# A change to a kernel

A Trainium2 kernel in Tile. Each change is traced through the code before it is run; then its result is given, and at the end why.

## The inputs

From the reference program:

~~~python
D_MODEL = 1024
BATCH = 1
SEQ = 1024
DEPTH = 1
HEAD_DIM = 64
N_ATTN_HEADS = 8
N_GMLP_GROUPS = 8
D_ATTN = N_ATTN_HEADS * HEAD_DIM
D_GMLP = N_GMLP_GROUPS * HEAD_DIM
D_MIX = D_ATTN + D_GMLP
D_IN = 3 * D_ATTN + 2 * D_GMLP
DILATIONS = ((128, 1), (512, 4), (2048, 16))
ROPE_THETA = 500000.0
ROPE_DIM = HEAD_DIM // 4
CHUNK = 128
D_FF = 2816
CONV_WIDTH = 3
D_PLE = 256
LN_EPS = 1e-5
ALPHA = (2.0 * DEPTH) ** 0.25
BETA = (8.0 * DEPTH) ** -0.25
NEG_INF = -1e30
kernel_name = "hybrid_dilated_attn_gmlp_deepnorm_layer"
_first_inputs = setup_inputs
_narrow_inputs = setup_inputs
~~~

The reference program's inputs, by name, type and shape:

~~~text
x: float32 [1, 1024, 1024]
p: float32 [1, 1, 1024, 256]
positions: int32 [1, 1024]
w_in: float32 [1, 1024, 2560]
ln_z_g: float32 [1, 512]
ln_z_b: float32 [1, 512]
w_s: float32 [1, 8, 128, 128]
b_s: float32 [1, 8, 128]
w_o: float32 [1, 1024, 1024]
ln1_g: float32 [1, 1024]
ln1_b: float32 [1, 1024]
w_ff_a: float32 [1, 1024, 2816]
w_ff_b: float32 [1, 1024, 2816]
conv_w: float32 [1, 3, 2816]
conv_b: float32 [1, 2816]
w_ff_down: float32 [1, 2816, 1024]
ln2_g: float32 [1, 1024]
ln2_b: float32 [1, 1024]
w_ple_gate: float32 [1, 1024, 1024]
b_ple_gate: float32 [1, 1024]
w_ple_in: float32 [1, 256, 1024]
ln3_g: float32 [1, 1024]
ln3_b: float32 [1, 1024]
~~~

## The kernel

This version passes the check below. Parts that the changes do not touch are left out, as marked.

~~~python
import collections
import math
from contextlib import ExitStack
import concourse.bass as bass
import concourse.tile as tile
from concourse import mybir
from concourse._compat import with_exitstack
import concourse._compat as _compat
def _warn_once_fixed(msg, *args, **kwargs):
    kwargs.pop("level", None)
    pass
_compat.warn_once_per_call_stack = _warn_once_fixed
_compat.log.warn_once_per_call_stack = _warn_once_fixed
try:
    import concourse.bass as _b
    _b.log.warn_once_per_call_stack = _warn_once_fixed
except Exception:
    pass
F32 = mybir.dt.float32
F32R = mybir.dt.float32r
I32 = mybir.dt.int32
AF = mybir.ActivationFunctionType
OP = mybir.AluOpType
PSUM = bass.MemoryType.PSUM
DRAM = bass.MemoryType.DRAM
S = 1024
DM = 1024
NT = S // 128
KB = DM // 128
H = 8
DH = 64
DFF = 2816
NF = DFF // 128
NG = NF // 2
DPLE = 256
ALPHA = 2.0 ** 0.25
EPS = 1e-5
NEG = -1e30
INV_FREQ = [1.0, 0.1939227432012558, 0.03760603070259094, 0.007292664609849453,
            0.0014142135623842478, 0.00027424818836152554, 5.3182957344688475e-05,
            1.0313385246263351e-05]
MAGIC = 12582912.0
TWO_PI = (6.28125, 0.0019350051879882812, 3.0199159819567e-07)
PI_CLAMP = 3.1415925
@with_exitstack
def hybrid_layer(ctx, tc, x, xT, pT, pos, w_in, ln_z_g, ln_z_b, w_sT, b_sT, w_o,
# ... lines 47 to 49 left out
    PE, ACT, DVE, POOL, SP = nc.tensor, nc.scalar, nc.vector, nc.gpsimd, nc.sync
    ctx.enter_context(tc.manual_schedule())
    consts = ctx.enter_context(tc.tile_pool(name="consts", bufs=1))
    pool = ctx.enter_context(tc.tile_pool(name="pool", bufs=1))
    small = ctx.enter_context(tc.tile_pool(name="small", bufs=2))
    dram = ctx.enter_context(tc.tile_pool(name="dram", bufs=1, space=DRAM))
    def big(shape, dt, name):
        return pool.tile(shape, dt, name=name, tag="L", bufs=3)
    def page(shape, dt, name):
        return pool.tile(shape, dt, name=name, tag="pg", bufs=24)
    def wpage(shape, dt, name):
        return pool.tile(shape, dt, name=name, tag="w", bufs=12)
    def rawpage(shape):
        return pool.tile(shape, F32, name="raw", tag="raw", bufs=2)
    psR = ctx.enter_context(tc.tile_pool(name="psR", bufs=1, space=PSUM, side="right"))
    psL, n_t, n_d = [], [0], [0]
    def psum_left(name):
        close_psum()
        cm = tc.tile_pool(name=name, bufs=2, space=PSUM)
        psL.extend([cm.__enter__(), cm])
    def close_psum():
        if psL:
            psL[1].__exit__(None, None, None)
            psL.clear()
    def ps1(tag):
        if tag == "T":
            tag = ("D1", "B", "B")[n_t[0] % 3]
            n_t[0] += 1
        if tag == "P":
            return psL[0].tile([128, 512], F32, name=tag, tag=tag, bufs=4)
        if tag in ("S", "O"):
            return psL[0].tile([128, 512], F32, name=tag, tag=tag, bufs=2)
        return psR.tile([128, 512], F32, name=tag, tag=tag, bufs=2 if tag == "B" else 1)
    def psA(name):
        return psL[0].tile([128, 1024], F32, name=name, tag="A", bufs=2)
    def psB(name):
        return ps1("B")
    def psD(name):
        n_d[0] += 1
        return ps1(f"D{(n_d[0] + 1) % 2}")
    def copy(eng, dst, src):
        if eng is ACT:
            ACT.activation(dst, src, AF.Copy)
        else:
            eng.tensor_copy(dst, src)
    def split(hi, lo, src, hi_eng=ACT, lo_eng=DVE):
        copy(hi_eng, hi, src)
        lo_eng.tensor_tensor(lo, src, hi.bitcast(F32), OP.subtract)
    def load_w(src, shape, name, hi_eng=ACT, lo_eng=POOL, parts=1, alloc=wpage):
        raw = rawpage(shape)
        hi = alloc(shape, F32R, name + "h")
        lo = alloc(shape, F32R, name + "l")
        n = shape[1] // parts
        for q in range(parts):
            SP.dma_start(raw[:, q * n:(q + 1) * n], src[:, q * n:(q + 1) * n])
        for q in range(parts):
            sl = slice(q * n, (q + 1) * n)
            split(hi[:, sl], lo[:, sl], raw[:, sl], hi_eng, lo_eng)
        return hi, lo
    def mm3(ps, sh, sl, mh, ml, first, last, chain=False):
        PE.matmul(ps, sh, mh, start=first, stop=False, skip_group_check=chain)
        PE.matmul(ps, sh, ml, start=False, stop=False, skip_group_check=chain)
        PE.matmul(ps, sl, mh, start=False, stop=last, skip_group_check=chain)
    def bcast(dst, vec, n, eng=SP):
        eng.dma_start(dst, bass.AP(tensor=vec.tensor, offset=vec.offset, ap=[[0, 128], [1, n]]))
        return dst
    ctx.callback(close_psum)
    psum_left("psA1")
    ident = consts.tile([128, 128], F32, name="ident")
    mask = consts.tile([128, S], F32, name="mask")
    posi = consts.tile([128, NT], I32, name="posi")
    inv = consts.tile([128, 8], F32, name="inv")
    bs = consts.tile([128, H], F32, name="bs")
    cw = consts.tile([128, NF, 4], F32, name="cw")
    warm = wpage([128, 512], mybir.dt.bfloat16, "warm")
    DVE.memset(warm, 0.0)
    neghalf = consts.tile([128, 1], F32, name="neghalf")
    POOL.memset(neghalf, -0.5)
    negone = consts.tile([128, 4], F32, name="negone")
    POOL.memset(negone, -1.0)
    cos_t = consts.tile([128, NT, 8], F32, name="cos_t")
    sin_t = consts.tile([128, NT, 8], F32, name="sin_t")
    def ln_stats(src, n, eps=EPS):
        nch = n // 512
        st = small.tile([128, 2, 6], F32, name="st", bufs=2)
        for c in range(nch):
            DVE.bn_stats(st[:, c, :], src[:, c * 512:(c + 1) * 512])
        return ln_rs(st[:, 0:nch, :], eps)
    def ln_rs(st, eps):
        mv = small.tile([128, 2], F32, name="mv", bufs=3)
        DVE.bn_aggr(mv, st)
        rs = small.tile([128, 1], F32, name="rs", bufs=3)
        POOL.tensor_scalar(rs, mv[:, 1:2], eps, None, op0=OP.add)
        POOL.tensor_tensor(rs, rs, neghalf, OP.pow)
        return mv, rs
    def ln_dve(dst, src, mv, rs, g_bc, b_bc):
        DVE.scalar_tensor_tensor(dst, src, mv[:, 0:1], g_bc, op0=OP.subtract, op1=OP.mult)
        DVE.scalar_tensor_tensor(dst, dst, rs[:, 0:1], b_bc, op0=OP.mult, op1=OP.add)
    def ln_act_pool(dst, src, mv, rs, g_bc, b_bc):
        nb = small.tile([128, 1], F32, name="nb", bufs=2)
        DVE.scalar_tensor_tensor(nb, mv[:, 0:1], -1.0, rs, op0=OP.mult, op1=OP.mult)
        ACT.activation(dst, src, AF.Identity, bias=nb[:, 0:1], scale=rs[:, 0:1])
        POOL.tensor_tensor(dst, dst, g_bc, OP.mult)
        POOL.tensor_tensor(dst, dst, b_bc, OP.add)
    x1acc_d = dram.tile([NT, 128, DM], F32, name="x1acc_d")
    x1_d = dram.tile([NT, 128, DM], F32, name="x1_d")
    hid_d = dram.tile([NG, 128, 7, 512], F32, name="hid_d")
    xh = [[None] * 4 for _ in range(2)]
    xl = [[None] * 4 for _ in range(2)]
    def load_x(kh, tp, parts=1):
        raw = page([128, 4, 256], F32, "xraw")
        xh[kh][tp] = page([128, 4, 256], F32R, "xh")
        xl[kh][tp] = page([128, 4, 256], F32R, "xl")
        st = 4 // parts
        for k in range(0, 4, st):
            SP.dma_start(raw[:, k:k + st, :], xT[kh, tp, :, k:k + st, :])
        for k in range(0, 4, st):
            split(xh[kh][tp][:, k:k + st, :], xl[kh][tp][:, k:k + st, :], raw[:, k:k + st, :])
    def xs(a, k, i):
        return a[k // 4][i // 2][:, k % 4, (i % 2) * 128:(i % 2 + 1) * 128]
    class Loader:
        def __init__(self, srcs, shape, name, lo_eng=POOL):
            self.srcs, self.shape, self.name, self.lo_eng = srcs, shape, name, lo_eng
            self.done = []
        def load(self, n=1):
            for _ in range(n):
                self.done.append(load_w(self.srcs[len(self.done)], self.shape, self.name, lo_eng=self.lo_eng))
        def __getitem__(self, k):
            return self.done[k]
    def group(g, lo_eng=DVE):
        return Loader([w_in[g, s] for s in range(4)], [128, 2, 512], "wi", lo_eng)
    W = []
# ... lines 182 to 205 left out
    for _ in range(10):
        PE.matmul(zt[0][:, 0:512], warm[:, 0:128], warm, start=True, stop=True)
    zbanks = [zt[0][:, 0:512], zt[0][:, 512:1024], zt[1][:, 0:512], zt[1][:, 512:1024],
              psB("zB"), psB("zB2"), psD("zD"), psD("zD2")]
# ... lines 210 to 216 left out
    W = Wu
# ... lines 218 to 220 left out
    def z_norm(i, zz, stats):
        ln_dve(zz, zz, *stats, gbz[:, 0, :], gbz[:, 1, :])
        split(znh[:, i, :], znl[:, i, :], zz)
    for tp in range(4):
# ... lines 225 to 230 left out
        for t in range(2):
            stats = ln_stats(z[:, t, :], 512)
            if z_prev:
                z_norm(*z_prev.pop())
            z_prev.append((2 * tp + t, z[:, t, :], stats))
    z_norm(*z_prev.pop())
    def dense_pair(j, W, pa):
        for k in range(KB):
            mh = W[k // 2][0][:, k % 2, :]
            ml = W[k // 2][1][:, k % 2, :]
            for t in range(2):
                i = 2 * j + t
                mm3(pa[:, t * 512:(t + 1) * 512], xs(xh, k, i), xs(xl, k, i), mh, ml, k == 0, k == KB - 1)
            yield
    def run(gen):
        for _ in gen:
            pass
    u = big([128, NT, 512], F32, "u")
    def gmlp(ch):
        for g in range(H):
            ps = (psB if g % 2 else psD)("gps")[:, 0:256]
            psv = ps.rearrange("p (c d) -> p c d", c=4)
            cs, gs = slice(4 * ch, 4 * ch + 4), slice(g * 64, (g + 1) * 64)
            mm3(psv, wsh[:, g, :], wsl[:, g, :], znh[:, cs, gs], znl[:, cs, gs], True, True)
            uv = u[:, cs, gs]
            DVE.scalar_tensor_tensor(uv, psv, bs[:, g:g + 1], uv, op0=OP.add, op1=OP.mult)
            yield
    gms = {}
    def gm_T(i):
        gt = psB("gt")
        for k in range(4):
            PE.transpose(gt[:, k * 128:(k + 1) * 128], u[:, i, k * 128:(k + 1) * 128], ident)
        gm = page([128, 2, 512], F32R, "gm")
        split(gm[:, 0, :], gm[:, 1, :], gt)
        gms[i] = gm
    def wo_mm(ps, a, hf, WO):
        cs = slice(hf * 512, (hf + 1) * 512)
        for k in range(4):
            mm3(ps, a(0, k), a(1, k), WO[k][0][:, cs], WO[k][1][:, cs], k == 0, k == 3)
    WOL = Loader([w_o[4 + k] for k in range(4)], [128, 1024], "wol", DVE)
    for j in range(4):
# ... lines 272 to 303 left out
    def wo_low(i):
        gm = gms.pop(i)
        xr = page([128, DM], F32, "xr")
        ACT.dma_start(xr, x[i * 128:(i + 1) * 128, :])
        for hf in range(2):
            ps = psD("wops")
            wo_mm(ps, lambda hl, k: gm[:, hl, k * 128:(k + 1) * 128], hf, WOL)
            xsl = xr[:, hf * 512:(hf + 1) * 512]
            DVE.scalar_tensor_tensor(xsl, xsl, ALPHA, ps, op0=OP.mult, op1=OP.add)
        if i > 0:
            ACT.dma_start(x1acc_d[i - 1], xrs.pop(i - 1))
        xrs[i] = xr
    for i in range(NT):
# ... lines 317 to 323 left out
    Wv.load(2)
    ACT.dma_start(x1acc_d[NT - 1], xrs.pop(NT - 1))
    rp = page([128, 3, NT, 8], F32, "rp")
    posf, ang, nn = rp[:, 0, 0, :], rp[:, 1], rp[:, 2]
# ... lines 328 to 330 left out
    for sc in (1024.0, 1.0):
        DVE.tensor_scalar(nn, ang, 1.0 / (2.0 * math.pi * sc), MAGIC, op0=OP.mult, op1=OP.add)
        DVE.tensor_scalar(nn, nn, -MAGIC, None, op0=OP.add)
        for cc in TWO_PI:
            DVE.scalar_tensor_tensor(ang, nn, -cc * sc, ang, op0=OP.mult, op1=OP.add)
    DVE.tensor_scalar(ang, ang, PI_CLAMP, -PI_CLAMP, op0=OP.min, op1=OP.max)
    ACT.activation(sin_t, ang, AF.Sin)
    DVE.tensor_scalar(nn, ang, -1.0, None, op0=OP.mult)
# ... lines 339 to 341 left out
    KE = big([128, 4, S], F32R, "KE")
    KO = big([128, 4, S], F32R, "KO")
    VL = big([128, 4, H, 128], F32R, "VL")
    VP = {}
    def vs(kb):
        if kb < 4:
            return VL[:, kb]
        if kb not in VP:
            VP[kb] = page([128, H, 128], F32R, "VP")
        return VP[kb]
    W = Wv
# ... lines 353 to 363 left out
    def rope(tok, j):
        tv = tok.rearrange("p a (h d) -> p a h d", h=H)
        cb = cos_t[:, 2 * j:2 * j + 2, None, :].to_broadcast([128, 2, H, 8])
        sb = sin_t[:, 2 * j:2 * j + 2, None, :].to_broadcast([128, 2, H, 8])
        r = page([128, 4, 2, H, 8], F32, "rt")
        x1 = tv[:, :, :, 0:8]
        x2 = tv[:, :, :, 8:16]
        POOL.tensor_tensor(r[:, 0], x1, cb, OP.mult)
        POOL.tensor_tensor(r[:, 1], x2, sb, OP.mult)
        POOL.tensor_tensor(r[:, 2], x2, cb, OP.mult)
        POOL.tensor_tensor(r[:, 3], x1, sb, OP.mult)
        POOL.tensor_tensor(x1, r[:, 0], r[:, 1], OP.subtract)
        POOL.tensor_tensor(x2, r[:, 2], r[:, 3], OP.add)
    def tok_T(tok, t, tag="B"):
        kt = ps1(tag)
        for k in range(4):
            PE.transpose(kt[:, k * 128:(k + 1) * 128], tok[:, t, k * 128:(k + 1) * 128], ident)
        return kt.rearrange("p (a b) -> p a b", a=4)
    def k_post(j, tok, t):
        kt = tok_T(tok, t)
        ts = slice((2 * j + t) * 128, (2 * j + t + 1) * 128)
        copy(ACT, KE[0:64, :, ts], kt[0:64])
        copy(ACT, KO[64:128, :, ts], kt[64:128])
        DVE.tensor_tensor(KE[64:128, :, ts], kt[0:64], KE[0:64, :, ts].bitcast(F32), OP.subtract)
        DVE.tensor_tensor(KO[0:64, :, ts], kt[64:128], KO[64:128, :, ts].bitcast(F32), OP.subtract)
    QE, QO, QLE, QLO = {}, {}, {}, {}
    def q_post(j, t):
        tok = q_toks[j]
        if t == 0:
            QE[j] = page([128, 4, 256], F32R, "qe")
            QO[j] = page([128, 4, 256], F32R, "qo")
            QLE[j] = page([128, 4, 256], F32R, "qle")
            QLO[j] = page([128, 4, 256], F32R, "qlo")
        qe, qo, qle, qlo = QE[j], QO[j], QLE[j], QLO[j]
        kt = tok_T(tok, t, "T")
        ts = slice(t * 128, (t + 1) * 128)
        copy(ACT, qe[0:64, :, ts], kt[0:64])
        copy(ACT, qo[64:128, :, ts], kt[64:128])
        copy(ACT, qo[0:64, :, ts], kt[64:128])
        def rest():
            copy(DVE, qe[64:128, :, ts], kt[0:64])
            DVE.tensor_tensor(qle[0:64, :, ts], kt[0:64], qe[0:64, :, ts].bitcast(F32), OP.subtract)
            DVE.tensor_tensor(qlo[64:128, :, ts], kt[64:128], qo[64:128, :, ts].bitcast(F32), OP.subtract)
            copy(POOL, qle[64:128, :, ts], qle[0:64, :, ts].bitcast(F32))
            copy(POOL, qlo[0:64, :, ts], qlo[64:128, :, ts].bitcast(F32))
        return rest
    W = Wk
    Wq = group(0)
    post = None
    for j in range(4):
        pa = psA("kps")
        g = dense_pair(j, W, pa)
        if post is not None:
            for t in range(2):
                for _ in range(5 - 3 * t):
                    next(g)
                k_post(*post, t)
        run(g)
        if j == 1:
            Wq.load(2)
        if j == 3:
            Wq.load(2)
        tok = page([128, 2, 512], F32, "tok")
        ACT.activation(tok.rearrange("p a b -> p (a b)"), pa, AF.Copy)
        rope(tok, j)
        post = (j, tok)
    W = Wq
    q_toks = {}
    def q_dense(j):
        tok = page([128, 2, 512], F32, "tok")
        for t in range(2):
            ps = ps1("O") if j == 1 and t == 1 else ps1("D0")
            i = 2 * j + t
            for k in range(KB):
                mm3(ps, xs(xh, k, i), xs(xl, k, i), W[k // 2][0][:, k % 2, :], W[k // 2][1][:, k % 2, :],
                    k == 0, k == KB - 1)
                if k % 2 == 1 and k < KB - 1:
                    yield
            ACT.activation(tok[:, t, :], ps, AF.Copy, scale=0.125)
            yield
        rope(tok, j)
        q_toks[j] = tok
    pa = psA("qps")
    g = dense_pair(0, W, pa)
    for t in range(2):
        for _ in range(5 - 3 * t):
            next(g)
        k_post(*post, t)
    run(g)
    q_toks[0] = page([128, 2, 512], F32, "tok")
    ACT.activation(q_toks[0].rearrange("p a b -> p (a b)"), pa, AF.Copy, scale=0.125)
    rope(q_toks[0], 0)
    psum_left("psSO")
    WOU = []
    def load_wou():
        for k in range(4):
            raw = rawpage([128, DM])
            hi = wpage([128, DM], F32R, "wouh")
            lo = wpage([128, DM], F32R, "woul")
            WOU.append((hi, lo))
            SP.dma_start(raw, w_o[k])
            if k:
                yield
            for hf in range(2):
                cs = slice(hf * 512, (hf + 1) * 512)
                copy(ACT, hi[:, cs], raw[:, cs])
                yield
                POOL.tensor_tensor(lo[:, cs], raw[:, cs], hi[:, cs].bitcast(F32), OP.subtract)
            if k == 0:
                yield
    unit_state = {}
    dens, rds, rbs = {}, {}, {}
    mixes = {}
    def unit_PV(I, h, m, pt):
        st = unit_state[I, h]
        if m == 0:
            st["o"] = ps1("O")
        o = st["o"]
        if m == 0 and h % 2:
            rb = rbs.pop((I, h // 2))
            for part in range(2):
                PE.transpose(o[:, 256 + part * 128:384 + part * 128], rb[:, part, :], ident)
        for kb in (2 * m, 2 * m + 1):
            full = kb <= 2 * I
            src = (kb - 2 * m) * 256
            osl = o[:, 0:256] if full else o[:, 128:256]
            wd = 256 if full else 128
            v = vs(kb)[:, h, :]
            for hl in range(2):
                PE.matmul(osl, v, pt[:, hl, src:src + wd], start=kb == 0 and hl == 0,
                          stop=kb == 2 * I + 1 and hl == 1)
        if m == I and h % 2 == 0:
            rb = rbs[I, h // 2] = small.tile([128, 2, 128], F32, name="rb", bufs=1)
            copy(POOL, rb.rearrange("p a (b c) -> p a b c", c=64),
                 rds.pop((I, h // 2))[:, :, :, None].to_broadcast([128, 2, 2, 64]))
    def unit_out(I, h):
        st = unit_state.pop((I, h))
        o = st["o"]
        p, odd = divmod(h, 2)
        if h == 0:
            mixes[I] = wpage([128, 4, 256], F32, "mixf")
        r, r2 = (slice(64, 128), slice(0, 64)) if odd else (slice(0, 64), slice(64, 128))
        mix = mixes[I][r, p, :]
        copy(ACT, mix, o[r2, 0:256])
        later.append(lambda: DVE.tensor_tensor(mix, o[r, 0:256], mix, OP.add))
        if odd:
            both = mixes[I][:, p, :]
            later.append(lambda: DVE.tensor_tensor(both, both, o[:, 256:512], OP.mult))
    x1 = {}
    lnp = []
    def ln1_gen(i, quick):
        xr = x1[i]
        st = small.tile([128, 2, 6], F32, name="st", bufs=2)
        for c in range(2):
            DVE.bn_stats(st[:, c, :], xr[:, c * 512:(c + 1) * 512])
            if not quick:
                yield
        mv = small.tile([128, 2], F32, name="mv", bufs=3)
        DVE.bn_aggr(mv, st)
        rs = small.tile([128, 1], F32, name="rs", bufs=3)
        POOL.tensor_scalar(rs, mv[:, 1:2], EPS, None, op0=OP.add)
        POOL.tensor_tensor(rs, rs, neghalf, OP.pow)
        if quick:
            ln_dve(xr, xr, mv, rs, *lnp)
            SP.dma_start(x1_d[i], xr)
            return
        yield
        nb = small.tile([128, 1], F32, name="nb", bufs=2)
        POOL.tensor_scalar(nb, mv[:, 0:1], rs[:, 0:1], -1.0, op0=OP.mult, op1=OP.mult)
        yield
        yield
        yield
        ACT.activation(xr, xr, AF.Identity, bias=nb[:, 0:1], scale=rs[:, 0:1])
        yield
        for par, op in ((lnp[0], OP.mult), (lnp[1], OP.add)):
            for hf in range(2):
                cs = slice(hf * 512, (hf + 1) * 512)
                POOL.tensor_tensor(xr[:, cs], xr[:, cs], par[:, cs], op)
                yield
                yield
        SP.dma_start(x1_d[i], xr)
    sides = []
    def advance():
        for g in list(sides):
            if next(g, "end") == "end":
                sides.remove(g)
    mix_hl = {}
    def mix_pages():
        return wpage([128, 4, 256], F32R, "mixh"), wpage([128, 4, 256], F32R, "mixl")
    def early_mix(I):
        mh, ml = mix_hl[I] = mix_pages()
        mf = mixes[I]
        copy(ACT, mh[:, 0:3], mf[:, 0:3])
        later.append(lambda: DVE.tensor_tensor(ml[:, 0:3], mf[:, 0:3], mh[:, 0:3].bitcast(F32), OP.subtract))
    def wo_up(I):
        if not lnp:
            lnp.append(bcast(page([128, DM], F32, "g1"), ln1_g, DM))
            lnp.append(bcast(page([128, DM], F32, "b1"), ln1_b, DM))
        mf = mixes.pop(I)
        mh, ml = mix_hl.pop(I, None) or mix_pages()
        for t in range(2):
            xr = x1[2 * I + t] = page([128, DM], F32, "x1")
            SP.dma_start(xr, x1acc_d[2 * I + t])
        for ps in ((slice(3, 4),) if I == 3 else (slice(0, 2), slice(2, 4))):
            copy(ACT, mh[:, ps], mf[:, ps])
            yield "stop"
            DVE.tensor_tensor(ml[:, ps], mf[:, ps], mh[:, ps].bitcast(F32), OP.subtract)
        if I < 3:
            yield "stop"
        for t in range(2):
            xr = x1[2 * I + t]
            ts = slice(t * 128, (t + 1) * 128)
            for hf in range(2):
                cs = slice(hf * 512, (hf + 1) * 512)
                ps = ps1("D1" if I == 3 and hf else "D0")
                for k in range(4):
                    mm3(ps, mh[:, k, ts], ml[:, k, ts], WOU[k][0][:, cs], WOU[k][1][:, cs], k == 0, k == 3)
                    if k < 3:
                        yield
                DVE.tensor_tensor(xr[:, cs], xr[:, cs], ps, OP.add)
                yield "stop"
            sides.append(ln1_gen(2 * I + t, I == 3))
    def s_chunks(I):
        out = []
        for part in range(2):
            n = (2 * I + part + 1) * 128
            out += [(part, c0, min(512, n - c0), c0 + 512 >= n) for c0 in range(0, n, 512)]
        return out
    def unit_S(I, h, chunk):
        part, c0, w_, last = chunk
        st = unit_state.setdefault((I, h), {})
        n = (2 * I + part + 1) * 128
        p, odd = divmod(h, 2)
        ts = slice(part * 128, (part + 1) * 128)
        q_hi = (QO if odd else QE)[I][:, p, ts]
        K = KO if odd else KE
        q_lo = (QLO if odd else QLE)[I][:, p, ts]
        if part == 0 and c0 == 0:
            if not odd:
                dens[I, p] = small.tile([128, 2, 2], F32, name="den", bufs=4)
            st["den"] = dens[I, p]
            st["nmx"] = small.tile([128, 4], F32, name="nmx", bufs=5)
            st["sp"] = page([128, S], F32, "sp")
            st[0] = st["sp"][:, 0:n]
        elif part == 1 and c0 == 0:
            if I < 2:
                st[1] = st["sp"][:, n - 128:2 * n - 128]
            else:
                st["sp2"] = page([128, S], F32, "sp2")
                st[1] = st["sp2"][:, 0:n]
        if I == 0 and part == 1:
            o = st["ps"][:, 128:128 + w_]
        else:
            o = ps1("S")
            st["ps"] = o
            o = o[:, 0:w_]
        PE.matmul(o, q_hi, K[:, p, c0:c0 + w_], start=True, stop=False)
        PE.matmul(o, q_lo, K[:, p, c0:c0 + w_], start=False, stop=True)
        m0 = S - n + c0
        acc = st["nmx"][:, 2 * part + c0 // 512:2 * part + c0 // 512 + 1]
        prev = 3e38 if c0 == 0 else st["nmx"][:, 2 * part:2 * part + 1]
        if last:
            st["m", part] = acc
        dst = st[part][:, c0:c0 + w_]
        def ttr():
            DVE.tensor_tensor_reduce(dst, o, mask[:, m0:m0 + w_], op0=OP.add, op1=OP.min,
                                     accum_out=acc, scale=-1.0, scalar=prev)
        return ttr
    def unit_exp(I, h, part):
        st = unit_state[I, h]
        ACT.activation(st[part], st[part], AF.Exp, bias=st["m", part], scale=-1.0,
                       accum_out=st["den"][:, part, h % 2:h % 2 + 1])
        if part == 1 and h % 2:
            rd = rds[I, h // 2] = small.tile([128, 2, 2], F32, name="rd", bufs=5)
            POOL.tensor_tensor(rd.rearrange("p a b -> p (a b)"),
                               dens.pop((I, h // 2)).rearrange("p a b -> p (a b)"), negone, OP.pow)
    def unit_T(I, h, m):
        st = unit_state[I, h]
        pp = ps1("T")
        blocks = [(0, 2 * m), (1, 2 * m)] + ([(0, 2 * m + 1)] if m < I else []) + [(1, 2 * m + 1)]
        for n, (part, kb) in enumerate(blocks):
            PE.transpose(pp[:, n * 128:(n + 1) * 128], st[part][:, kb * 128:(kb + 1) * 128], ident)
        w_ = len(blocks) * 128
        pt = page([128, 2, 512], F32R, "pt")
        copy(ACT, pt[:, 0, 0:w_], pp[:, 0:w_])
        later.append(lambda: DVE.tensor_tensor(pt[:, 1, 0:w_], pp[:, 0:w_], pt[:, 0, 0:w_].bitcast(F32),
                                               OP.subtract))
        return pt
    units = [(I, h) for I in range(4) for h in range(H)]
    pages_of = [1 if I < 2 else 2 for I, h in units]
    due = []
    later = []
    queue = []
    def pump(k):
        for _ in range(k):
            while queue:
                r = next(queue[0], "end")
                if r != "end":
                    break
                queue.pop(0)
            if queue and r == "stop":
                return
    def attention(plan):
        slot = 0
        s_ptr = 0
        pending = []
        outs = []
        def flush(keep):
            while len(pending) > keep:
                a = pending.pop(0)
                unit_PV(*a)
                if a[2] == a[0]:
                    outs.append(a[:2])
        for n in range(-3, len(units)):
            if n in plan:
                plan[n]()
            news = []
            v = s_ptr
            if v < len(units) and v - n <= 3 and sum(pages_of[max(n, 0):v + 1]) <= 6:
                news = [(v, ch) for ch in s_chunks(units[v][0])]
                s_ptr += 1
            banks = units[n][0] + 1 if n >= 0 else 1
            for m in range(banks):
                take = -(-len(news) // (banks - m))
                ttrs = [unit_S(*units[v], ch) for v, ch in news[:take]]
                for f in ttrs + later:
                    f()
                later.clear()
                for d in [d for d in due if d[0] <= slot]:
                    due.remove(d)
                    d[2]()
                for v, ch in news[:take]:
                    if ch[3]:
                        due.append((slot + 1, "e", lambda v=v, p=ch[0]: unit_exp(*units[v], p)))
                news = news[take:]
                if n >= 0:
                    I, h = units[n]
                    pt = unit_T(I, h, m)
                    pending.append((I, h, m, pt))
                    flush(3)
                if posts and slot >= posts[0][0] and posts[0][1] in q_toks:
                    later.append(q_post(*posts.pop(0)[1:]))
                pump(rate[0])
                for o in outs:
                    unit_out(*o)
                outs.clear()
                advance()
                slot += 1
        for f in later:
            f()
        later.clear()
        flush(0)
        for o in outs:
            unit_out(*o)
        for d in due:
            d[2]()
        for f in later:
            f()
    class XOp:
        def __init__(self, alloc):
            self.hl = alloc()
        def dst(self, hl, j):
            cs = slice(j * 128, (j + 1) * 128)
            if len(self.hl) == 1:
                return [(self.hl[0][:, hl, :, cs], slice(0, 4))]
            return [(self.hl[2 * hl + c][:, :, cs], slice(2 * c, 2 * c + 2)) for c in range(2)]
        def mov(self, hl, k):
            if len(self.hl) == 1:
                return self.hl[0][:, hl, k, :]
            return self.hl[2 * hl + k // 2][:, k % 2, :]
    def op_big():
        return [big([128, 2, 4, 512], F32R, "xop")]
    def op_pages(alloc):
        return lambda: [alloc([128, 2, 512], F32R, "xop") for _ in range(4)]
    op_alloc = {"B11": op_big, "B21": op_big, "T2": op_big, "B22": op_pages(wpage),
                "T3": op_pages(page), "T1": op_pages(page), "T4": op_pages(page)}
    xops, tc12, tc34 = {}, {}, {}
    def t_pair(eng, j):
        e, o = x1[2 * j], x1[2 * j + 1]
        t = tc12[j] = page([128, DM], F32, "tc12")
        eng.tensor_tensor(t[:, 0:512], o[:, 0:512], e[:, 0:512], OP.subtract)
        eng.tensor_tensor(t[:, 512:1024], o[:, 512:1024], t[:, 0:512], OP.subtract)
    def t_pair2(eng, j):
        o = x1[2 * j + 1]
        t = tc34[j] = page([128, DM], F32, "tc34")
        eng.tensor_tensor(t[:, 0:512], o[:, 512:1024], o[:, 0:512], OP.subtract)
    def t_pair3(eng, j):
        e, t = x1[2 * j], tc34[j]
        eng.tensor_tensor(t[:, 512:1024], e[:, 512:1024], tc12[j][:, 512:1024], OP.subtract)
    def op_src(op, j):
        if op == "B11":
            return x1[2 * j][:, 0:512]
        if op == "B21":
            return x1[2 * j][:, 512:1024]
        if op == "B22":
            return x1[2 * j + 1][:, 512:1024]
        t = tc12 if op in ("T1", "T2") else tc34
        return t[j][:, 0:512] if op in ("T1", "T3") else t[j][:, 512:1024]
    def op_T(op, j, tag="B", defer=False):
        if op not in xops:
            xops[op] = XOp(op_alloc[op])
        ps = ps1(tag)
        src = op_src(op, j)
        for k in range(4):
            PE.transpose(ps[:, k * 128:(k + 1) * 128], src[:, k * 128:(k + 1) * 128], ident)
        pv = ps.rearrange("p (a b) -> p a b", a=4)
        his, los = xops[op].dst(0, j), xops[op].dst(1, j)
        for hi, sl in his:
            copy(ACT, hi, pv[:, sl])
        def sub():
            for (hi, sl), (lo, _) in zip(his, los):
                DVE.tensor_tensor(lo, pv[:, sl], hi.bitcast(F32), OP.subtract)
        if defer:
            later.append(sub)
        else:
            sub()
    def xt_gen():
        for j in range(2):
            for op in ("B11", "B21"):
                op_T(op, j, tag="S", defer=True)
                yield "stop"
    rate = [1]
# ... lines 786 to 800 left out
    def at_12():
        pump(20)
        sides.append(wou)
    def at_17():
        while next(wou, "end") != "end":
            pass
        rate[0] = 2
        queue.append(wo_up(0))
    def at_20():
        queue.append(wo_up(1))
    def at_25():
        rate[0] = 1
        queue.append(wo_up(2))
    attention({12: at_12, 17: at_17, 20: at_20, 25: at_25,
               30: lambda: queue.append(xt_gen()), 31: lambda: early_mix(3)})
    pump(100)
    raws = {}
    def load_raw(w, g, e):
        src = w_a if w == 0 else w_b
        r = rawpage([128, DM]) if e == 0 else wpage([128, DM], F32, "wraw")
        SP.dma_start(r, src[2 * g + e])
        raws[w, e] = r
    SEQ = ("A11", "A12", "S2", "S1", "S3", "S4", "A22")
    XOPS = ("B11", "B21", "T2", "T1", "T3", "B22", "T4")
    wops, s24 = {}, {}
    LO, HI = slice(0, 512), slice(512, 1024)
    def prep_s(w, eng):
        r0, r1 = raws[w, 0], raws[w, 1]
        t = s24[w] = page([128, DM], F32, "s24")
        eng.tensor_tensor(r0[:, LO], r0[:, LO], r1[:, LO], OP.subtract)
        eng.tensor_tensor(t[:, LO], r1[:, HI], r0[:, LO], OP.subtract)
    def prep(q, alloc=None, eng=POOL):
        if q >= NG * 14:
            return
        g, r = divmod(q, 14)
        p, w = divmod(r, 2)
        op = SEQ[p]
        alloc = alloc or wpage
        r0, r1 = raws[w, 0], raws.get((w, 1))
        if op == "S2":
            if g:
                prep_s(w, DVE)
            t = s24[w]
            DVE.tensor_tensor(t[:, HI], r0[:, HI], t[:, LO], OP.subtract)
            DVE.tensor_tensor(r1[:, LO], r1[:, LO], r1[:, HI], OP.add)
        src = {"A11": (r0, LO), "A12": (r0, HI), "S2": (s24.get(w), LO), "S3": (r0, LO), "A22": (r1, HI),
               "S1": (r1, LO), "S4": (s24.get(w), HI)}[op]
        t = alloc([128, 2, 4, 128], F32R, "wop")
        split(t[:, 0].rearrange("p a b -> p (a b)"), t[:, 1].rearrange("p a b -> p (a b)"), src[0][:, src[1]],
              ACT, eng)
        wops[q] = t
        if op == "S3" and g + 1 < NG:
            load_raw(w, g + 1, 0)
        if op == "A22" and g + 1 < NG:
            load_raw(w, g + 1, 1)
    banks, ctile, tt = {}, {}, {}
    CHAIN = "XYXZXZX"
    OUT = ((0, 0), (0, 0), (0, 1), (1, 1), (1, 1), (0, 1), (1, 0))
    def eo(t, e):
        return t.rearrange("p (j e c) -> p e j c", e=2, c=128)[:, e]
    def blk(t):
        return t.rearrange("p (j c) -> p j c", c=128)
    def product(q, cs=slice(0, 512)):
        g, r = divmod(q, 14)
        p, w = divmod(r, 2)
        c = CHAIN[p]
        if p in (0, 1, 3) and cs.start == 0:
            banks[c, w] = ps1("P" if c == "X" else ("D0", "D1")[w] if c == "Z" or g == 0 else "B")
        bank = banks[c, w]
        t, x = wops[q], xops[XOPS[p]]
        if cs.stop == 512:
            del wops[q]
        for k in range(4):
            mm3(bank[:, cs], t[:, 0, k, :], t[:, 1, k, :], x.mov(0, k)[:, cs], x.mov(1, k)[:, cs],
                k == 0 and p in (0, 1, 3) and cs.start == 0, k == 3, True)
    def evac(q):
        g, r = divmod(q, 14)
# ... lines 878 to 885 left out
        if p in (0, 2, 3, 6):
            copy(ACT, dst, bank)
        else:
            DVE.tensor_tensor(dst, dst, bank, OP.add)
    def conv1(g, e):
        f = 2 * g + e
        c = ctile.pop((g, 0, e))
        t = tt[g, e] = page([128, S], F32, "ht")
        ACT.activation(t, c, AF.Identity, bias=cw[:, f, 3:4], scale=cw[:, f, 2:3])
        DVE.scalar_tensor_tensor(t[:, 1:S], c[:, 0:S - 1], cw[:, f, 1:2], t[:, 1:S], op0=OP.mult, op1=OP.add)
        DVE.scalar_tensor_tensor(t[:, 2:S], c[:, 0:S - 2], cw[:, f, 0:1], t[:, 2:S], op0=OP.mult, op1=OP.add)
    def conv2(g, e):
        ACT.activation(tt[g, e], tt[g, e], AF.Gelu)
    def conv3(g, e):
        POOL.tensor_tensor(tt[g, e], tt[g, e], ctile[g, 1, e], OP.mult)
    def hid_out(g):
        t0, t1 = tt.pop((g, 0)), tt.pop((g, 1))
        c0, c1 = ctile.pop((g, 1, 0)), ctile.pop((g, 1, 1))
        DVE.tensor_tensor(blk(c0[:, LO]), eo(t0, 0), eo(t0, 1), OP.subtract)
        DVE.tensor_tensor(blk(c0[:, HI]), eo(t1, 1), blk(c0[:, LO]), OP.subtract)
        DVE.tensor_tensor(blk(c1[:, LO]), eo(t1, 0), blk(c0[:, HI]), OP.subtract)
        DVE.tensor_tensor(blk(c1[:, HI]), eo(t0, 1), eo(t1, 1), OP.add)
        hv = hid_d[g].rearrange("p o (j c) -> p o j c", c=128)
        SP.dma_start(hv[:, 0], eo(t0, 0))
        SP.dma_start(hv[:, 1], eo(t1, 0))
        SP.dma_start(hv[:, 2], eo(t1, 1))
        SP.dma_start(hid_d[g][:, 3:5, :], c0.rearrange("p (a b) -> p a b", a=2))
        SP.dma_start(hid_d[g][:, 5:7, :], c1.rearrange("p (a b) -> p a b", a=2))
    HIDX = {"A11": 0, "A12": 1, "A22": 2, "S3": 3, "S2": 4, "S4": 5, "S1": 6}
    n = 0
    for r in wo_up(3):
        n += 1
        if n == 2:
            for w in range(2):
                load_raw(w, 0, 0)
        if n in (3, 7, 11):
            t_pair(POOL, n // 4)
        if n in (8, 10):
            op_T("B11" if n == 8 else "B21", 2)
        if n in (7, 8, 10, 11):
            prep(n - 7 if n < 9 else n - 8, page, DVE if n < 9 else POOL)
        if n in (7, 9):
            load_raw(n // 9, 0, 1)
        if n in (1, 3):
            t_pair2(DVE, n // 3)
        if n in (9, 12):
            op_T("T2", n // 12)
        advance()
    psum_left("psP")
    prep_s(0, POOL)
    for q in range(4):
        product(q, slice(0, 256))
        if q == 0:
            op_T("B11", 3)
            while sides:
                advance()
            t_pair(DVE, 3)
            prep_s(1, POOL)
        if q == 1:
            op_T("B21", 3)
        if q == 2:
            op_T("T2", 2)
    DSEQ = ("A11", "A12", "S2", "S1", "S3", "S4", "A22")
    wd0, wd1 = [], []
    aops, bops, araw = {}, {}, {}
    def load_wd0(q):
        wd0.append(big([128, 4, DM], F32, "wd0"))
        for g in range(4 * q, min(4 * q + 4, NG)):
            SP.dma_start(wd0[q][:, g % 4, LO], w_down[2 * g, :, LO])
    def load_wd1(n):
        for g in range(len(wd1), min(len(wd1) + n, NG)):
            wd1.append(page([128, DM], F32, "wd1"))
            SP.dma_start(wd1[g][:, LO], w_down[2 * g + 1, :, LO])
    def load_wd_rest(n):
        for _ in range(min(n, len(rest))):
            g = rest.pop(0)
            SP.dma_start(wd0[g // 4][:, g % 4, HI], w_down[2 * g, :, HI])
            SP.dma_start(wd1[g][:, HI], w_down[2 * g + 1, :, HI])
    rest = list(range(NG))
    def load_x1(n):
        for i in order[len(x1r):len(x1r) + n]:
            x1r.append(i)
            x1[i] = page([128, DM], F32, "x1r")
            SP.dma_start(x1[i], x1_d[i])
    x1r = []
    order = [0, 2, 4, 6, 1, 3, 5, 7]
    starts = [(p, g) for p in range(7) for g in range(0, NG, 2)]
    def fetch():
        if not starts:
            return
        p, g = starts.pop(0)
        m = min(2, NG - g)
        r = rawpage([128, 2, 512])
        SP.dma_start(r[:, 0:m, :], hid_d[g:g + m].rearrange("g p o n -> p g o n")[:, :, HIDX[DSEQ[p]], :])
        for c in range(m):
            araw[p * NG + g + c] = r
    def add_down(n):
        for first, f in ((12, 0), (18, 1), (23, 2), (29, 3)):
            g = n - first
            if not 0 <= g < NG:
                continue
# ... lines 987 to 992 left out
            elif f == 2:
                DVE.tensor_tensor(b21, b21, b11, OP.subtract)
            else:
                DVE.tensor_tensor(b11, b22, b11, OP.subtract)
    def prep_down(n):
        if n >= 7 * NG:
            return
        p, g = divmod(n, NG)
        ra = araw.pop(n)[:, g % 2, :]
        A = aops[n] = wpage([128, 2, 512], F32R, "aop")
        split(A[:, 0], A[:, 1], ra)
        if g % 2 or g == NG - 1:
            fetch()
        w0 = wd0[g // 4][:, g % 4, :]
        if p in (0, 2, 3):
            src = w0[:, LO]
        elif p == 4:
            src = w0[:, HI]
        else:
            src = wd1[g][:, HI if p == 5 else LO]
        B = bops[n] = wpage([128, 2, 512], F32R, "bop")
        split(B[:, 0], B[:, 1], src)
    swap = {2: lambda: load_wd0(0), 3: lambda: (fetch(), fetch()), 4: lambda: load_wd0(1),
            6: lambda: load_wd0(2), 9: lambda: load_wd1(2), 11: lambda: prep_down(0), 12: lambda: load_wd1(2),
            13: lambda: prep_down(1)}
    first = {1: "T2 3", 2: "B22 0", 3: "T1 0 T1 1", 4: "T1 2 T1 3", 5: "T3 0 T3 1", 6: "T3 2 T3 3",
             7: "B22 1 B22 2", 8: "B22 3", 9: "T4 0 T4 1", 10: "T4 2 T4 3"}
    todo = collections.defaultdict(list)
    LOOK = 5
    for q in range(NG * 14):
        if q >= 14 * (NG - 1) and q % 14 in swap:
            swap[q % 14]()
        product(q, slice(256, 512) if q < 4 else slice(0, 512))
        if q > 0:
            evac(q - 1)
        if q == 0:
            t_pair2(POOL, 2)
            t_pair2(POOL, 3)
        if 0 < q < 5:
            t_pair3(POOL, q - 1)
        a = first.get(q, "").split()
        for op, j in zip(a[::2], a[1::2]):
            op_T(op, int(j))
        for f, *a in todo.pop(q, ()):
            f(*a)
        if q + LOOK >= 4:
            if q == 0:
                prep(4)
            prep(q + LOOK)
        if q % 14 == 0:
            g = q // 14
# ... lines 1044 to 1046 left out
    DEST = [(0, 0), (0, 0), (0, 1), (1, 1), (1, 1), (0, 1), (1, 0)]
# ... lines 1048 to 1050 left out
    def evac_down(e, hf, j, bank):
        d = x1[2 * j + e][:, HI if hf else LO]
        if (e, hf, j) in touched:
            DVE.tensor_tensor(d, d, bank, OP.add)
        else:
            touched.add((e, hf, j))
            DVE.scalar_tensor_tensor(d, d, ALPHA, bank, op0=OP.mult, op1=OP.add)
    def drain(k):
        for _ in range(min(k, len(evq))):
            evac_down(*evq.pop(0))
    def down_product(p, hook=None):
        c = CHAIN[p]
        if p in (0, 1, 3):
            dbank[c] = [ps1(t) for t in (("P",) * 4 if p == 0 else ("B", "B", "D0", "D1"))]
        bank = dbank[c]
        for g in range(NG):
            n = p * NG + g
            A, B = aops.pop(n), bops.pop(n)
            for j in range(4):
                cs = slice(j * 128, (j + 1) * 128)
                mm3(bank[j], A[:, 0, cs], A[:, 1, cs], B[:, 0], B[:, 1], g == 0 and p in (0, 1, 3), g == NG - 1, True)
            if n == 0:
                evac(14 * NG - 1)
            for f, *a in todo.pop(14 * NG + n, ()):
                f(*a)
            add_down(n)
# ... lines 1077 to 1092 left out
    def load_gate(k):
        graw[k] = page([128, DM], F32, "graw")
        SP.dma_start(graw[k], w_gate[k])
    def split_gate(k):
        if wgh[k // 4] is None:
            wgh[k // 4] = big([128, 4, DM], F32R, "wgh")
        if k == 0:
            wgl0.append(big([128, 4, DM], F32R, "wgl0"))
        hi = wgh[k // 4][:, k % 4, :]
        lo = wgl0[0][:, k, :] if k < 4 else wpage([128, DM], F32R, "wgl")
        split(hi, lo, graw.pop(k))
        wg[k] = (hi, lo)
    plraw, pl = [], []
    def load_ple(k):
        plraw.append(page([128, DM], F32, "plraw"))
        SP.dma_start(plraw[-1], w_ple[k] if k < 2 else pT[k - 2])
    def split_ple():
        hi, lo = page([128, DM], F32R, "plh"), page([128, DM], F32R, "pll")
        split(hi, lo, plraw.pop(0), ACT, POOL if len(pl) % 2 else DVE)
        pl.append((hi, lo))
    g2 = bcast(page([128, DM], F32, "g2"), ln2_g, DM, SP)
    b2 = bcast(page([128, DM], F32, "b2"), ln2_b, DM, SP)
    x2T = {}
    def x2_T(i, split_banks=False):
        x2h = page([128, KB, 128], F32R, "x2h")
        x2l = page([128, KB, 128], F32R, "x2l")
        if split_banks:
            pts = [ps1("B"), ps1("B")]
        else:
            pt = psA("x2p")
# ... lines 1123 to 1132 left out
    def gate(i, nxt, mid):
        x2h, x2l = x2T.pop(i)
        ts = slice(i * 128, (i + 1) * 128)
        last = nxt is None
        th = page([128, DM], F32, "th")
        pieces = [slice(0, 512), slice(512, 768), slice(768, 1024)] if last else [slice(0, 512), slice(512, 1024)]
        st = small.tile([128, 3, 6], F32, name="st3", bufs=1)
        for n, cs in enumerate(pieces):
            w_ = cs.stop - cs.start
            pp = psB("pp")[:, 0:w_]
            for k in range(2):
                mm3(pp, plp[k][0][:, ts], plp[k][1][:, ts], plw[k][0][:, cs], plw[k][1][:, cs], k == 0, k == 1)
            ps = psD("gps2")[:, 0:w_]
            for k in range(KB):
                mm3(ps, x2h[:, k, :], x2l[:, k, :], wg[k][0][:, cs], wg[k][1][:, cs], k == 0, k == KB - 1)
            t = th[:, cs]
            DVE.tensor_tensor(t, ps, bg[:, cs], OP.add)
            ACT.activation(t, t, AF.Tanh, scale=0.5)
            DVE.scalar_tensor_tensor(t, t, 1.0, pp, op0=OP.add, op1=OP.mult)
            DVE.scalar_tensor_tensor(t, x1[i][:, cs], 2.0 * ALPHA, t, op0=OP.mult, op1=OP.add)
            if n == 0:
                if not last:
                    x2_T(nxt)
                if mid:
                    mid()
            DVE.bn_stats(st[:, n, :], t)
        mv, rs = ln_rs(st[:, 0:len(pieces), :], 4.0 * EPS)
        if not last:
            ln_act_pool(th, th, mv, rs, g3, b3)
            SP.dma_start(out[i * 128:(i + 1) * 128, :], th)
# ... lines 1163 to 1172 left out
    def ln2(i):
        mv, rs = ln_stats(x1[i], DM)
        return lambda: ln_dve(x1[i], x1[i], mv, rs, g2, b2)
    rests = []
    def hook5(g):
        for k, a, b in ((4, 1, 3), (5, 2, 4), (6, 3, 5), (7, 4, 6), (0, 6, 8), (1, 7, 9), (2, 8, 10), (3, 9, 11)):
            if g == a:
                load_gate(k)
            if g == b:
                split_gate(k)
    def hook6(g):
# ... lines 1184 to 1193 left out
        if g in (2, 5, 8):
            rests.pop()()
        if g == 6:
            x2_T(0, True)
    bg = None
    down_product(5, hook5)
# ... lines 1200 to 1208 left out
def kernel(**inputs):
# ... lines 1210 to 1247 left out
    lay["c_inv"] = np.array(INV_FREQ, np.float32)
    nc = bacc.Bacc("TRN2", target_bir_lowering=False, num_devices=1)
    arrays, args = {}, {}
    for name, v in lay.items():
        v = np.ascontiguousarray(v)
        arrays[f"in_{name}_dram"] = v
        args[name] = nc.dram_tensor(f"in_{name}_dram", v.shape, mybir.dt.from_np(v.dtype),
                                    kind="ExternalInput").ap()
    args["out"] = nc.dram_tensor("out_0_dram", (S, DM), F32, kind="ExternalOutput").ap()
# ... lines 1257 to 1261 left out
~~~

## The check

Each version is built for the chip and then run in the instruction-level simulator with its race detector on. The run must end, and the outputs must be finite and agree with the reference within bounds. A version can fail by a data race, a semaphore race, a deadlock, NaN or inf, wrong values, a read of memory that it has not written, or a refusal by the build. The simulator fills memory that was never written with NaN and refuses most reads of bytes that still belong to an earlier tile. Tile gives a tile its slot at its first write; tiles of one tag take their slots in the order in which the code first writes them, while other ready work may be reordered; a deadlock over slots is found when the kernel is built.

## Change 1, to the kernel above

~~~diff
--- before.py
+++ after.py
@@ -387,13 +387,20 @@
         DVE.tensor_tensor(KE[64:128, :, ts], kt[0:64], KE[0:64, :, ts].bitcast(F32), OP.subtract)
         DVE.tensor_tensor(KO[0:64, :, ts], kt[64:128], KO[64:128, :, ts].bitcast(F32), OP.subtract)
     QE, QO, QLE, QLO = {}, {}, {}, {}
+    q_lows = []
+    def zero_q_lows():
+        e, o = page([128, 4, 256], F32R, "qle"), page([128, 4, 256], F32R, "qlo")
+        POOL.memset(e[64:128].bitcast(F32), 0.0)
+        POOL.memset(o[0:64].bitcast(F32), 0.0)
+        q_lows.append((e, o))
     def q_post(j, t):
         tok = q_toks[j]
         if t == 0:
             QE[j] = page([128, 4, 256], F32R, "qe")
             QO[j] = page([128, 4, 256], F32R, "qo")
-            QLE[j] = page([128, 4, 256], F32R, "qle")
-            QLO[j] = page([128, 4, 256], F32R, "qlo")
+            if j:
+                zero_q_lows()
+            QLE[j], QLO[j] = q_lows.pop()
         qe, qo, qle, qlo = QE[j], QO[j], QLE[j], QLO[j]
         kt = tok_T(tok, t, "T")
         ts = slice(t * 128, (t + 1) * 128)
@@ -404,8 +411,6 @@
             copy(DVE, qe[64:128, :, ts], kt[0:64])
             DVE.tensor_tensor(qle[0:64, :, ts], kt[0:64], qe[0:64, :, ts].bitcast(F32), OP.subtract)
             DVE.tensor_tensor(qlo[64:128, :, ts], kt[64:128], qo[64:128, :, ts].bitcast(F32), OP.subtract)
-            copy(POOL, qle[64:128, :, ts], qle[0:64, :, ts].bitcast(F32))
-            copy(POOL, qlo[0:64, :, ts], qlo[64:128, :, ts].bitcast(F32))
         return rest
     W = Wk
     Wq = group(0)
@@ -450,6 +455,7 @@
             next(g)
         k_post(*post, t)
     run(g)
+    zero_q_lows()
     q_toks[0] = page([128, 2, 512], F32, "tok")
     ACT.activation(q_toks[0].rearrange("p a b -> p (a b)"), pa, AF.Copy, scale=0.125)
     rope(q_toks[0], 0)
@@ -494,7 +500,7 @@
                           stop=kb == 2 * I + 1 and hl == 1)
         if m == I and h % 2 == 0:
             rb = rbs[I, h // 2] = small.tile([128, 2, 128], F32, name="rb", bufs=1)
-            copy(POOL, rb.rearrange("p a (b c) -> p a b c", c=64),
+            copy(ACT, rb.rearrange("p a (b c) -> p a b c", c=64),
                  rds.pop((I, h // 2))[:, :, :, None].to_broadcast([128, 2, 2, 64]))
     def unit_out(I, h):
         st = unit_state.pop((I, h))
@@ -584,13 +590,18 @@
                 yield "stop"
             sides.append(ln1_gen(2 * I + t, I == 3))
     def s_chunks(I):
+        if I == 0:
+            return [[(0, 0, 128, True, 0), (1, 0, 256, True, 128)]]
+        if I == 2:
+            return [[(0, 0, 512, False, 0)], [(1, 0, 512, False, 0)],
+                    [(0, 512, 128, True, 0), (1, 512, 256, True, 128)]]
         out = []
         for part in range(2):
             n = (2 * I + part + 1) * 128
-            out += [(part, c0, min(512, n - c0), c0 + 512 >= n) for c0 in range(0, n, 512)]
+            out += [[(part, c0, min(512, n - c0), c0 + 512 >= n, 0)] for c0 in range(0, n, 512)]
         return out
     def unit_S(I, h, chunk):
-        part, c0, w_, last = chunk
+        part, c0, w_, last, off = chunk
         st = unit_state.setdefault((I, h), {})
         n = (2 * I + part + 1) * 128
         p, odd = divmod(h, 2)
@@ -611,12 +622,9 @@
             else:
                 st["sp2"] = page([128, S], F32, "sp2")
                 st[1] = st["sp2"][:, 0:n]
-        if I == 0 and part == 1:
-            o = st["ps"][:, 128:128 + w_]
-        else:
-            o = ps1("S")
-            st["ps"] = o
-            o = o[:, 0:w_]
+        if off == 0:
+            st["ps"] = ps1("S")
+        o = st["ps"][:, off:off + w_]
         PE.matmul(o, q_hi, K[:, p, c0:c0 + w_], start=True, stop=False)
         PE.matmul(o, q_lo, K[:, p, c0:c0 + w_], start=False, stop=True)
         m0 = S - n + c0
@@ -685,17 +693,17 @@
             banks = units[n][0] + 1 if n >= 0 else 1
             for m in range(banks):
                 take = -(-len(news) // (banks - m))
-                ttrs = [unit_S(*units[v], ch) for v, ch in news[:take]]
+                news, now = news[take:], [(v, ch) for v, chs in news[:take] for ch in chs]
+                ttrs = [unit_S(*units[v], ch) for v, ch in now]
                 for f in ttrs + later:
                     f()
                 later.clear()
                 for d in [d for d in due if d[0] <= slot]:
                     due.remove(d)
                     d[2]()
-                for v, ch in news[:take]:
+                for v, ch in now:
                     if ch[3]:
                         due.append((slot + 1, "e", lambda v=v, p=ch[0]: unit_exp(*units[v], p)))
-                news = news[take:]
                 if n >= 0:
                     I, h = units[n]
                     pt = unit_T(I, h, m)
@@ -838,8 +846,7 @@
         alloc = alloc or wpage
         r0, r1 = raws[w, 0], raws.get((w, 1))
         if op == "S2":
-            if g:
-                prep_s(w, DVE)
+            prep_s(w, DVE)
             t = s24[w]
             DVE.tensor_tensor(t[:, HI], r0[:, HI], t[:, LO], OP.subtract)
             DVE.tensor_tensor(r1[:, LO], r1[:, LO], r1[:, HI], OP.add)
@@ -932,7 +939,6 @@
             op_T("T2", n // 12)
         advance()
     psum_left("psP")
-    prep_s(0, POOL)
     for q in range(4):
         product(q, slice(0, 256))
         if q == 0:
@@ -940,11 +946,11 @@
             while sides:
                 advance()
             t_pair(DVE, 3)
-            prep_s(1, POOL)
         if q == 1:
             op_T("B21", 3)
         if q == 2:
             op_T("T2", 2)
+            op_T("T2", 3)
     DSEQ = ("A11", "A12", "S2", "S1", "S3", "S4", "A22")
     wd0, wd1 = [], []
     aops, bops, araw = {}, {}, {}
@@ -1015,7 +1021,7 @@
     swap = {2: lambda: load_wd0(0), 3: lambda: (fetch(), fetch()), 4: lambda: load_wd0(1),
             6: lambda: load_wd0(2), 9: lambda: load_wd1(2), 11: lambda: prep_down(0), 12: lambda: load_wd1(2),
             13: lambda: prep_down(1)}
-    first = {1: "T2 3", 2: "B22 0", 3: "T1 0 T1 1", 4: "T1 2 T1 3", 5: "T3 0 T3 1", 6: "T3 2 T3 3",
+    first = {2: "B22 0", 3: "T1 0 T1 1", 4: "T1 2 T1 3", 5: "T3 0 T3 1", 6: "T3 2 T3 3",
              7: "B22 1 B22 2", 8: "B22 3", 9: "T4 0 T4 1", 10: "T4 2 T4 3"}
     todo = collections.defaultdict(list)
     LOOK = 5
~~~

### Trace

1. The hunks in order.
   - q_post / zero_q_lows: two F32R pages (tag "pg") now come from a helper. POOL memsets e[64:128] and o[0:64], and the two POOL copies into those halves go.
   - A call of the helper is added before q_toks[0].
   - unit_PV: the rb broadcast copy moves from POOL to ACT.
   - s_chunks, unit_S and attention: chunks become lists with a PSUM offset. I=0 and I=2 put two parts into one "S" bank.
   - prep: prep_s(w, DVE) now runs for g=0 too, and the two POOL calls ahead of the main loop go.
   - op_T("T2", 3) moves from q=1 of the main loop to q=2 of the four-product loop, and "first" loses entry 1.

2. Does the zero half change the scores? KE[0:64] holds high k and KE[64:128] holds low k. qe holds high q in both halves, so q_hi gives qh·kh + qh·kl. The old q_lo gave ql·kh + ql·kl; the new one gives only ql·kh. For odd heads, KO[64:128] is high and KO[0:64] is low. qlo[64:128] is the low q, matching high k, and o[0:64] is zero, matching low k. The right halves are zeroed. The lost term is a product of two rounding residues, far below the other terms.

3. Is every byte of qle and qlo written before unit_S reads it? e[64:128] spans [64, 4, 256], so both t are covered by one memset. e[0:64] comes from rest(), through `DVE.tensor_tensor(qle[0:64, :, ts], ...)`, per t; qlo likewise in [64:128]. unit_S reads all 128 partitions at ts, so all four pieces have writers. The memset and the matmul meet on one tile, and the removed copies carried no hand-written wait.

4. Does q_lows.pop() ever meet an empty list? At j=0 the helper has run once, before q_toks[0] exists, and q_post(0, ·) cannot run without q_toks[0]. At j=1..3, t=0, `if j: zero_q_lows()` appends just before the pop. At t=1 nothing pops. If j=0 were posted after j=1, the LIFO pop would still return a valid zeroed pair.

5. Is a POOL memset through `.bitcast(F32)` on an F32R tile legal? Start partitions 64 and 0 with 64 rows, SBUF, 4-byte elements: nothing the engine forbids. Whether the builder wants matmul operands of that dtype to be produced as F32R is not something the Trainium skill states. Zero is exact in either form, so only a builder rule could bite. This stays a small open risk.

6. Do the pages overflow 24 slots? Before q_toks[0], dense_pair(0, Wq) is the last reader of the four tp=0 xh/xl pages, so 12 remain. Four VP pages make 16; the two new ones make 18, and the token page and the rope page make 20. The k tok has been read by k_post. Some room is left even if a few others live on. For j≥1, the old first writes of qle and qlo came in rest(), run after the next slot's unit_S calls. The new ones come at the end of the slot before, and no unit_T or unit_PV lies between. The population after both points is the same four Q pages. The posts list is left out.

7. rb on ACT: out is [128, 2, 2, 64], in is rd with a zero last step, three free dims each, F32, SBUF. ACT.activation with Copy takes that. Could ACT close a cycle? It waits for POOL's pow on rd, issued in unit_exp of h+1, and, with bufs=1, for the PE transposes of the previous rb. `rds.pop((I, h // 2))` already needed that pow to be earlier in program order, and the previous transposes are issued earlier too. Each wait points backwards.

8. Chunk arithmetic. I=0: n=128 and 256; offsets 0 and 128, widths 128 and 256, so columns 0..384 of 512. I=2: n=640 and 768. Part 0 is 512+128 and part 1 is 512+256, and the tails share a bank at 0 and 128. Mask starts: 1024−640+512=896 with 128, and 1024−768+512=768 with 256; both end at 1024. I=1 and I=3 get singleton lists with off 0. acc indices are 0,2 for the heads and 1,3 for the tails; prev for a tail is column 2*part, written by the head's ttr earlier on DVE.

9. Does the second group's start=True harm the first? Both matmuls of the first are issued before the second starts, and matmuls complete in program order. By the Trainium skill's page "PSUM — Partial Sum Buffer", the flag clears the bank's bits and leaves the data. The first sum is finished, so nothing later accumulates onto it. Both ttrs come after all matmuls of `now`, so no PE write is issued into the bank after the first DVE read of it.

10. Slot loop by hand. n=-3, v=0: one item, banks=1, take=1, now has two chunks, one bank. n=13 (I=1, banks 2), v=16 (I=2): three items, take=2 then 1. The first slot takes two "S" banks (bufs=2) and the second takes one bank with two chunks. n in I=2, v in I=2, banks=3: 1, 1, 1. n in I=2, v in I=3: four items, 2, 1, 1. No slot asks for more than two banks before its ttrs. off=128 always follows its off=0 partner in the same list, so st["ps"] is the right bank.

11. Exps: both parts of I=2 fall due one slot after the last item, as part 1 did. st["m", part] is set in unit_S, before the lambda runs. v runs ahead of n by two or more units, so unit_T finds the exps issued. sp2 is first written one item earlier; the rule `<= 6` pages still counts both pages of each unit from the moment it is admitted.

12. prep_s at g=0: prep(4) and prep(5) at q=0 are S2 for w=0 and 1. A11 and A12 (q 0..3) were split at n=7..11, before r0[:, LO] is overwritten. raws[w, 1] was loaded at n=7 and 9. s24[w] is written by prep_s before `t[:, HI]` uses t[:, LO]. S3, reading the changed r0 LO, comes at q=8 and 9. The s24 pages are taken later than before, which lowers pressure.

13. T2 3 early: op_src reads tc12[3][:, 512:1024]. t_pair(DVE, 3) ran at q=0 after the loop `while sides: advance()` finished x1[6] and x1[7]. xops["T2"] exists from n=9. Chains X and Y at g=0 use P and D banks, so B's two slots rotate among op_T calls only, each drained by ACT and DVE. T2 is first multiplied at q=4.

14. Weighing: no fault is met on the printed lines. The riskiest new access is the q_lo matmul over the half that only the memset writes, closed by `POOL.memset(e[64:128].bitcast(F32), 0.0)` and its partner for o. What remains is the builder's view of that bitcast and the slot pressure under the unseen posts list. The forecast is a pass.

Verdict before the run: it passes the check (chance of passing: 79 in 100).

### Result

The version passed the check.

## Why change 1 passed

A near version deadlocked:

~~~text
DeadlockException: Deadlock detected!
Tile raw_2679 (needed by I-2682, InstDMACopy from kernel.py::470) is waiting for a slot of tag 'raw' (without tag= or offset=, a tile's tag is its name) of pool 'pool' (bufs=2); all of that tag's slots are held by raw_2527, raw_2604.
Tile sp_2023 (needed by I-2029, InstCustomDveAnt from kernel.py::637) is waiting for a slot of tag 'pg' of pool 'pool' (bufs=24); all of that tag's slots are held by VP_1356, VP_1359, VP_1423, VP_1426, pt_1973, pt_2000, qe_2002, qle_1806, qle_2004, qlo_1807, qlo_2005, qo_1844, qo_2003, sp_1959, sp_1983, tok_1823, xh_131, xh_137, xh_167, xh_173, xl_132, xl_138, xl_168, xl_174.
[cut]
~~~

From that version to this one:

~~~diff
--- before.py
+++ after.py
@@ -399,7 +399,7 @@
             QE[j] = page([128, 4, 256], F32R, "qe")
             QO[j] = page([128, 4, 256], F32R, "qo")
-            if j == 1:
+            if j:
                 zero_q_lows()
-            QLE[j], QLO[j] = q_lows[j % 2]
+            QLE[j], QLO[j] = q_lows.pop()
         qe, qo, qle, qlo = QE[j], QO[j], QLE[j], QLO[j]
         kt = tok_T(tok, t, "T")
~~~

The easiest break was slots of tag "pg" (24) in early attention. `QLE[j], QLO[j] = q_lows.pop()` hands each j a pair of its own, and `if j:` makes a new pair for j = 1, 2, 3, so a pair can be released once its own block's scores have read it.

The near version made only two pairs and used `q_lows[j % 2]`, so the first pair also served j=2, and the second j=3; a tile is not released while later users remain. Its message lists 24 holders, among them `qle_1806`, `qlo_1807` and a second set `qe_2002`, `qo_2003`, `qle_2004`, `qlo_2005`. `qo_1844` is still held, but no matching earlier qe is. So the earlier even-head qe had been released, while `qle_1806`, with the same even-head readers in block 0, likely stayed only for j=2. `sp_2023` lacked one slot. In the passing version that low page can go with its qe, which likely supplies the slot.

The `raw_2679` wait is likely a consequence; the text is cut. The deciding rule, that tiles of one tag share `bufs` slots, is in the message and in `page`; that reuse lengthens a life follows from the code.

On a chip. No chip run of this version is shown, and a pass in the simulator leaves that open.

The trace in hindsight. The forecast was right. Step 4 came closest: it shows each j popping its own pair, but asks only whether the list is empty, not how long a page lives. Step 6 counts 20 of 24 before attention starts, with "Some room is left"; the near run fills all 24 later, with two sp, two pt and the second Q set alive, a moment never counted. It also rested partly on the left-out posts list. The result settles step 5's doubt about the F32R bitcast memset for the build, and step 14's slot pressure for this version. Steps 8 to 10, on the shared "S" bank, recount correctly.

To carry over. When a change preallocates or reuses pool tiles across blocks, count the tag's live tiles at the fullest later moment: a tile reused by a later block keeps its slot until that block's last reader, where a fresh tile per block can free it.
